# A change to a kernel

A Trainium2 kernel in Tile for eight cores. Each change is traced through the code before it is run; then its result is given, and at the end why.

## The inputs

From the reference program:

~~~python
D_MODEL = 1024
BATCH = 1
SEQ = 512
DEPTH = 1
SSM_EXPAND = 2
SSM_D_INNER = SSM_EXPAND * D_MODEL
SSM_HEAD_DIM = 64
SSM_N_HEADS = SSM_D_INNER // SSM_HEAD_DIM
SSM_N_GROUPS = 8
SSM_D_STATE = 128
SSM_CHUNK = 128
SSM_CONV_DIM = SSM_D_INNER + 2 * SSM_N_GROUPS * SSM_D_STATE
GDN_HEAD_K = 128
GDN_HEAD_V = 128
GDN_N_QK_HEADS = D_MODEL // GDN_HEAD_K
GDN_N_V_HEADS = 2 * GDN_N_QK_HEADS
GDN_KEY_DIM = GDN_N_QK_HEADS * GDN_HEAD_K
GDN_VAL_DIM = GDN_N_V_HEADS * GDN_HEAD_V
GDN_CHUNK = 64
GDN_CONV_DIM = 2 * GDN_KEY_DIM + GDN_VAL_DIM
CONV_K = 4
MLP_HIDDEN = 4 * D_MODEL
EPS = 1e-6
IN_SPLIT_SIZES = (SSM_D_INNER, SSM_CONV_DIM, SSM_N_HEADS, GDN_CONV_DIM, GDN_VAL_DIM,
                  GDN_N_V_HEADS, GDN_N_V_HEADS, D_MODEL, D_MODEL)
IN_PROJ_DIM = sum(IN_SPLIT_SIZES)
kernel_name = "hybrid_ssd_gdn_sandwich_adaln_block"
_first_inputs = setup_float32
_narrow_inputs = setup_float32
~~~

The reference program's inputs, by name, type and shape, before any split over the cores:

~~~text
x: bfloat16 [1, 512, 1024]
c: bfloat16 [1, 1024]
w_ada: bfloat16 [1, 1024, 6144]
b_ada: bfloat16 [1, 6144]
norm_mix_pre: bfloat16 [1, 1024]
norm_mix_post: bfloat16 [1, 1024]
w_in: bfloat16 [1, 1024, 14400]
ssm_conv_w: bfloat16 [1, 4, 4096]
ssm_conv_b: bfloat16 [1, 4096]
ssm_dt_bias: bfloat16 [1, 32]
ssm_A_log: bfloat16 [1, 32]
ssm_D: bfloat16 [1, 32]
ssm_norm_w: bfloat16 [1, 2048]
gdn_conv_w: bfloat16 [1, 4, 4096]
gdn_dt_bias: bfloat16 [1, 16]
gdn_A_log: bfloat16 [1, 16]
gdn_norm_w: bfloat16 [1, 128]
w_ssm_up: bfloat16 [1, 2048, 1024]
w_gdn_up: bfloat16 [1, 2048, 1024]
w_out: bfloat16 [1, 1024, 1024]
norm_mlp_pre: bfloat16 [1, 1024]
norm_mlp_post: bfloat16 [1, 1024]
w_mlp_up: bfloat16 [1, 1024, 4096]
w_mlp_down: bfloat16 [1, 4096, 1024]
~~~

## The kernel

This version passes the check below.

~~~python
import numpy as np
import ml_dtypes
import concourse.bass as bass
from concourse import mybir
BF = mybir.dt.bfloat16
F32 = mybir.dt.float32
U8 = mybir.dt.uint8
ACT = mybir.ActivationFunctionType
ALU = mybir.AluOpType
GROUPS = [list(range(8))]
EPS = 1e-6
S8 = ("core_a", "core_b", "hbm")
O_Z, O_X, O_B, O_C, O_DT = 0, 2048, 4096, 5120, 6144
O_Q, O_K, O_V, O_ZG, O_BG, O_AG, O_GS, O_GG = 6176, 7200, 8224, 10272, 12320, 12336, 12352, 13376
def input_shard_spec():
    return {
        "ssm_dt_bias": (None, S8), "ssm_A_log": (None, S8), "ssm_D": (None, S8),
        "gdn_dt_bias": (None, S8), "gdn_A_log": (None, S8), "ssm_norm_w": (None, S8),
        "w_mlp_up": (None, None, S8), "w_mlp_down": (None, S8, None),
    }
def _consts():
    i = np.arange(128)
    k, s = i[:, None], i[None, :]
    ident = (k == s)
    upper = (k <= s)
    lower = (k > s)
    ones = np.ones((128, 128))
    nstrict = -(k > s).astype(np.float32)
    em = np.zeros((128, 4, 2, 128))
    for r in range(8):
        for a in range(16):
            for t in range(4):
                for h in range(2):
                    em[r * 16 + a, t, h, h * 64 + t * 16 + a] = 1
    cb = np.concatenate([m.astype(np.float32) for m in (ident, upper, lower, ones, nstrict)] + [em.reshape(128, 1024)], 1)
    msk = np.zeros((128, 14, 128), np.uint8)
    for l in range(7):
        b = 1 << l
        m = ((k // b) % 2 == 1) & (s // b == k // b - 1)
        msk[:, 2 * l] = m
        msk[:, 2 * l + 1] = m.T
    pair = ((k % 64) == (s % 64)).astype(np.float32)
    half = np.zeros((128, 2, 128), np.float32)
    half[:, 0, :64] = 1
    half[:, 1, 64:] = 1
    cf = np.concatenate([ident.astype(np.float32), pair, half.reshape(128, 256)], 1).astype(np.float32)
    return cb.astype(ml_dtypes.bfloat16), msk.reshape(128, 14 * 128), cf
def kernel(tc, ins, outs):
    nc = tc.nc
    V, A, P, T = nc.vector, nc.scalar, nc.gpsimd, nc.tensor
    PW = nc.gpsimd
    out = outs[0]
    cb_np, msk_np, cf_np = _consts()
    cb_d = nc.inline_tensor(cb_np, name="cst_bf")
    mk_d = nc.inline_tensor(msk_np, name="cst_u8")
    cf_d = nc.inline_tensor(cf_np, name="cst_f32")
    pid = nc.sync.partition_id()
    pidg = nc.gpsimd.partition_id()
    with tc.sbuf_pool(name="ar", bufs=1) as AR, tc.sbuf_pool(name="w", bufs=1) as W, tc.sbuf_pool(name="sm", bufs=2) as SM, \
            tc.psum_pool(name="pa", bufs=3) as PA, tc.psum_pool(name="pb", bufs=3) as PB, tc.psum_pool(name="pc", bufs=2) as PC:
        S0 = 68 * 1024 + 256
        def at(off_kb, shape, dt, name):
            return AR.tile(shape, dt, name=name, offset=int(off_kb * 1024))
        def sat(off_kb, shape, dt, name):
            return AR.tile(shape, dt, name=name, offset=S0 + int(off_kb * 1024))
        def psa(dt=F32, n=512):
            return PA.tile([128, n], dt, name="psa", tag="psa")
        def psc(dt=F32, n=512):
            return PC.tile([128, n], dt, name="psc", tag="psc")
        def psb(dt=F32, n=512):
            return PB.tile([128, n], dt, name="psb", tag="psb")
        ctiny = W.tile([128, 8], F32, name="ctiny")
        V.memset(ctiny[:, 0:1], EPS)
        V.memset(ctiny[:, 1:2], 1.0)
        V.memset(ctiny[:, 2:6], -0.5)
        V.memset(ctiny[:, 6:7], EPS * EPS * 128)
        c_eps, c_one, c_mh, c_ee = ctiny[:, 0:1], ctiny[:, 1:2], ctiny[:, 2:6], ctiny[:, 6:7]
        xt = [at(12 + 2 * t, [128, 1024], BF, f"xt{t}") for t in range(4)]
        cT = W.tile([128, 8], BF, name="cT")
        wada = at(0, [128, 8, 3, 256], BF, "wada")
        bT = W.tile([128, 3, 2], BF, name="bT")
        mpre = W.tile([128, 8], BF, name="mpre")
        pida = nc.scalar.partition_id()
        def ada_load(j):
            nc.sync.dma_start(out=wada[:, :, j, :],
                              in_=ins["w_ada"][0][:, bass.ds(pid * 256 + j * 2048, 256)].rearrange("(k p) c -> p k c", p=128))
        def bada_load(j):
            nc.scalar.dma_start(out=bT[:, j, :], in_=ins["b_ada"][0, bass.ds(pida * 256 + j * 2048, 256)].rearrange("(h p) -> p h", p=128))
        nc.sync.dma_start(out=cT[:], in_=ins["c"][0].rearrange("(k p) -> p k", p=128))
        bada_load(0)
        cb = W.tile([128, cb_np.shape[1]], BF, name="cb")
        nc.scalar.dma_start(out=cb[:, 0:640], in_=cb_d[:, 0:640])
        nc.scalar.dma_start(out=mpre[:], in_=ins["norm_mix_pre"][0].rearrange("(k p) -> p k", p=128))
        A.preload_act_table_set("natural_log_exp_and_others")
        ada_load(0)
        for t in range(4):
            nc.sync.dma_start(out=xt[t][:], in_=ins["x"][0, t * 128:(t + 1) * 128, :])
        cf = W.tile([128, cf_np.shape[1]], F32, name="cf")
        ident, upper, lower, ones, nstrict = [cb[:, i * 128:(i + 1) * 128] for i in range(5)]
        em = cb[:, 640:1664].rearrange("p (i h m) -> p i h m", i=4, h=2)
        identf, pair = cf[:, 0:128], cf[:, 128:256]
        half = cf[:, 256:512].rearrange("p (h m) -> p h m", h=2)
        crow = W.tile([128, 128], BF, name="crow")
        rows = W.tile([128, 128], BF, name="rows")
        V.memset(crow[:], 0.0)
        P.memset(rows[:], 0.0)
        R_SCW, R_GCW, R_SCB = 0, 16, 32
        R_MPOST, R_LPRE, R_LPOST, R_SNW, R_GNW = 0, 8, 16, 24, 26
        scw, gcw = ins["ssm_conv_w"][0], ins["gdn_conv_w"][0]
        def two(src, n):
            return src.rearrange("t (b c) -> t b c", b=2)[:, :, bass.ds(pidg * n, n)]
        for r, n, src in (
                (R_GCW, 8, two(gcw[:, 0:2048], 128)),
                (R_GCW + 8, 8, gcw[:, bass.ds(pidg * 256 + 2048, 256)].rearrange("t (b c) -> t b c", b=2)),
                (R_SCW, 8, scw[:, bass.ds(pidg * 256, 256)].rearrange("t (b c) -> t b c", b=2)),
                (R_SCW + 8, 8, two(scw[:, 2048:4096], 128)),
                (R_SCB, 2, ins["ssm_conv_b"][0:1, bass.ds(pidg * 256, 256)].rearrange("o (a c) -> (o a) c", c=128)),
                (R_SCB + 2, 2, two(ins["ssm_conv_b"][0:1, 2048:4096], 128))):
            nc.gpsimd.dma_start(out=crow[r:r + n, :], in_=src)
        def conv_row(ti):
            return (R_SCW if ti < 4 else R_GCW) + ((ti % 4) // 2) * 8 + ti % 2
        vec = W.tile([128, 16], BF, name="vec")
        for off, n, nm in ((0, 2, "gdn_dt_bias"), (2, 4, "ssm_dt_bias"), (6, 2, "gdn_A_log"), (8, 4, "ssm_A_log")):
            nc.sync.dma_start(out=vec[:, off:off + n], in_=ins[nm][0:1, :].broadcast_to([128, n]))
        win = ins["w_in"][0]
        def wload(name, n, off, o):
            t = at(o, [128, 8, n], BF, name)
            nc.sync.dma_start(out=t[:], in_=win[:, bass.ds(pid * n + off, n)].rearrange("(k p) c -> p k c", p=128))
            return t
        wsm = at(20, [128, 8, 8], BF, "wsm")
        for o, n, off in ((0, 2, O_AG), (2, 4, O_DT), (6, 2, O_BG)):
            nc.sync.dma_start(out=wsm[:, :, o:o + n], in_=win[:, bass.ds(pid * n + off, n)].rearrange("(k p) c -> p k c", p=128))
        wk = wload("wk", 128, O_K, 20.25)
        wq = wload("wq", 128, O_Q, 22.25)
        wv = wload("wv", 256, O_V, 24.25)
        mk = W.tile([128, 14, 128], U8, name="mk")
        nc.sync.dma_start(out=mk[:], in_=mk_d[:, :].rearrange("p (a b) -> p a b", a=14))
        wB = wload("wB", 128, O_B, 28.25)
        wC = wload("wC", 128, O_C, 30.25)
        wx = wload("wx", 256, O_X, 32.25)
        nc.sync.dma_start(out=vec[:, 12:16], in_=ins["ssm_D"][0:1, :].broadcast_to([128, 4]))
        wz = wload("wz", 256, O_Z, 48)
        wzg = wload("wzg", 256, O_ZG, 52)
        ada_load(1)
        ada_load(2)
        wgs = wload("wgs", 128, O_GS, 56)
        wgg = wload("wgg", 128, O_GG, 58)
        nc.sync.dma_start(out=cb[:, 640:1664], in_=cb_d[:, 640:1664])
        nc.sync.dma_start(out=cf[:], in_=cf_d[:, :])
        xo = sat(22, [64, 1024], BF, "xo")
        nc.sync.dma_start(out=xo[:], in_=ins["x"][0, bass.ds(pid * 64, 64), :])
        for r, n, src in (
                (R_GNW, 1, ins["gdn_norm_w"][0:1, :]),
                (R_SNW, 2, ins["ssm_norm_w"][0].rearrange("(a c) -> a c", c=128)),
                (R_MPOST, 8, ins["norm_mix_post"][0].rearrange("(a c) -> a c", c=128)),
                (R_LPRE, 8, ins["norm_mlp_pre"][0].rearrange("(a c) -> a c", c=128)),
                (R_LPOST, 8, ins["norm_mlp_post"][0].rearrange("(a c) -> a c", c=128))):
            nc.sync.dma_start(out=rows[r:r + n, :], in_=src)
        wguB = W.tile([128, 8, 1024], BF, name="wguB")
        wguA = at(0, [128, 8, 1024], BF, "wguA")
        def wgu_load(t, q):
            for hf in range(2):
                nc.sync.dma_start(out=t[:, hf * 4:hf * 4 + 4, :], in_=ins["w_gdn_up"][0, q * 1024 + hf * 512:q * 1024 + hf * 512 + 512, :].rearrange("(k p) c -> p k c", p=128))
        wgu_load(wguB, 1)
        wguk = [wguA[:, k, :] for k in range(8)] + [wguB[:, k, :] for k in range(8)]
        def exchange(dst, src, stream=None, **kw):
            with tc.collective(replica_groups=GROUPS, shared_outs=[dst], sems=1, stream=stream) as cc:
                (recv,) = cc.sems
                inc = cc.remote_dma_broadcast_einops(dst, src, remote_sem=recv, **kw)
                cc.wait_inc(recv, inc, acquire=[dst])
        with tc.manual_schedule(engines={mybir.EngineType.PE, mybir.EngineType.Activation, mybir.EngineType.DVE, mybir.EngineType.Pool}):
            cs = SM.tile([128, 8], F32, name="cs")
            A.activation(cs[:], cT[:], ACT.Exp, scale=-1.0)
            V.tensor_scalar_add(cs[:], cs[:], 1.0)
            V.reciprocal(cs[:], cs[:])
            cact = SM.tile([128, 8], BF, name="cact")
            V.tensor_mul(cact[:], cs[:], cT[:])
            def mod_part(j0, n, name):
                ps = psb(F32, 8)
                for j in range(j0, j0 + n):
                    for hf in range(2):
                        c_ = (j - j0) * 2 + hf
                        for k in range(8):
                            T.matmul(ps[:, c_:c_ + 1], wada[:, k, j, hf * 128:hf * 128 + 128], cact[:, k:k + 1], start=k == 0, stop=k == 7)
                loc = W.tile([128, 2 * n], F32, name=name + "l")
                V.tensor_add(loc[:], ps[:, 0:2 * n], bT[:, j0:j0 + n, :].rearrange("p j h -> p (j h)"))
                full = W.tile([128, 8, 2 * n], F32, name=name)
                exchange(full[:], loc[:], repeat="R p f -> S p R f")
                return full
            hT = at(60, [128, 8, 512], BF, "hT")
            tps = [(psa if k < 2 else psc)(BF, 1024) for k in range(4)]
            xss = [SM.tile([128, 1], F32, name=f"ss{t}") for t in range(4)]
            xrs = [SM.tile([128, 1], F32, name=f"rs{t}") for t in range(4)]
            def x_sq(t):
                junk = sat(6 + 2 * t, [128, 1024], BF, f"junk{t}")
                if t % 2 == 0:
                    A.activation(junk[:], xt[t][:], ACT.Square, scale=1.0 / 32, accum_out=xss[t][:])
                else:
                    V.scalar_tensor_tensor(junk[:], xt[t][:], 1.0 / 1024, xt[t][:], ALU.mult, ALU.mult, accum_out=xss[t][:])
                P.tensor_scalar(xss[t][:], xss[t][:], EPS, 0.0, ALU.add, ALU.add)
                P.tensor_tensor(xrs[t][:], xss[t][:], c_mh[:, 0:1], ALU.pow)
            def x_tr(t):
                xn = sat(2 + 2 * (t % 2), [128, 1024], BF, f"xn{t}")
                V.tensor_scalar_mul(xn[:], xt[t][:], xrs[t][:])
                for k in range(8):
                    T.transpose(tps[k // 2][:, (k % 2) * 512 + t * 128:(k % 2) * 512 + t * 128 + 128], xn[:, k * 128:(k + 1) * 128], ident)
            modA = mod_part(0, 1, "modA")
            hps = psb()
            def heat(n):
                for _ in range(n):
                    T.matmul(hps[:], ident, cb[:, 0:512], start=True, stop=True)
            heat(8)
            x_sq(0)
            x_sq(1)
            x_sq(2)
            x_tr(0)
            x_sq(3)
            x_tr(1)
            x_tr(2)
            x_tr(3)
            heat(3)
            def bc(ap, n):
                return ap.unsqueeze(1).broadcast_to([128, n, ap.shape[-1]])
            eA = SM.tile([128, 6], F32, name="eA")
            A.activation(eA[:], vec[:, 6:12], ACT.Exp)
            sh1 = W.tile([128, 8], F32, name="sh1")
            S1 = W.tile([128, 8], F32, name="S1")
            V.scalar_tensor_tensor(S1[:], modA[:, 4:8, :].rearrange("p r h -> p (r h)"), 1.0, mpre[:], ALU.add, ALU.mult)
            V.tensor_copy(sh1[:], modA[:, 0:4, :].rearrange("p r h -> p (r h)"))
            def evict(k, act):
                src = tps[k // 2][:, (k % 2) * 512:(k % 2) * 512 + 512]
                if act:
                    A.activation(hT[:, k, :], src, ACT.Identity, bias=sh1[:, k:k + 1], scale=S1[:, k:k + 1])
                else:
                    V.tensor_scalar(hT[:, k, :], src, S1[:, k:k + 1], sh1[:, k:k + 1], ALU.mult, ALU.add)
            for k in (0, 1, 4):
                evict(k, True)
            for k in (2, 3, 6, 7, 5):
                evict(k, False)
            cr_ps = psb(BF, 128)
            T.transpose(cr_ps[:], crow[:], ident)
            cprm = W.tile([128, 128], BF, name="cprm")
            V.tensor_copy(cprm[:], cr_ps[:])
            cpb = W.tile([128, 4], F32, name="cpb")
            V.tensor_copy(cpb[:], cr_ps[:, R_SCB:R_SCB + 4])
            dg = at(36.25, [128, 8, 4, 128], BF, "dg")
            def mk_dg(ti, eng):
                r = conv_row(ti)
                cw = cprm[:, r:r + 8].rearrange("p (j b) -> p j b", b=2)[:, :, 0:1].broadcast_to([128, 4, 128])
                eng.tensor_tensor(dg[:, ti], bc(ident, 4), cw, ALU.mult)
            mk_dg(5, V)
            mk_dg(4, V)
            TT = sat(14, [128, 4, 2, 128], BF, "TT")
            RR = sat(16, [128, 4, 2, 128], BF, "RR")
            for g in range(2):
                V.tensor_copy(TT[:, 2 * g:2 * g + 2].rearrange("p c h l -> p (c h) l"), bc(ident, 4))
                V.tensor_copy(RR[:, 2 * g:2 * g + 2].rearrange("p c h l -> p (c h) l"), bc(ident, 4))
            def proj(wt, off):
                ps = psa()
                for i, k in enumerate((0, 2, 3, 1, 6, 7, 4, 5)):
                    T.matmul(ps[:], wt[:, k, off:off + 128], hT[:, k, :], start=i == 0, stop=i == 7)
                return ps
            coff = {"kT": 18, "qT": 19, "vT0": 20, "vT1": 21, "kn": 22, "qn": 23, "BT": 28, "CT": 29, "xT0": 30, "xT1": 31}
            def conv_in(ps, ti):
                ci = SM.tile([128, 516], BF, name="ci", bufs=3)
                V.memset(ci[:, 0:4], 0.0)
                if ti >= 4:
                    V.tensor_copy(ci[:, 4:516], ps[:])
                else:
                    A.copy(ci[:, 4:516], ps[:])
                return ci
            def conv_mm(ci, ti, name):
                p2 = psa()
                for j in range(4):
                    T.matmul(p2[:], dg[:, ti, j, :], ci[:, j + 1:j + 513], start=j == 0, stop=j == 3)
                return p2
            def conv_out(p2, ti, name):
                o = sat(coff[name], [128, 512], BF, name)
                if ti < 4:
                    A.activation(o[:], p2[:], ACT.Silu, bias=cpb[:, ti:ti + 1])
                else:
                    A.activation(o[:], p2[:], ACT.Silu)
                return o
            def conv(wt, off, ti, name):
                return conv_out(conv_mm(conv_in(proj(wt, off), ti), ti, name), ti, name)
            pk = proj(wk, 0)
            sps = psb()
            for c in range(4):
                for k in range(8):
                    T.matmul(sps[:, c * 8:c * 8 + 8], hT[:, k, c * 128:(c + 1) * 128], wsm[:, k, :], start=k == 0, stop=k == 7)
            pq = proj(wq, 0)
            sv = sps[:, 0:32].rearrange("p (c e) -> p c e", e=8)
            raw = SM.tile([128, 4, 6], F32, name="raw")
            V.tensor_tensor(raw[:], sv[:, :, 0:6], bc(vec[:, 0:6], 4), ALU.add)
            ax = SM.tile([128, 4, 6], F32, name="ax")
            V.scalar_tensor_tensor(ax[:], raw[:], -1.0, raw[:], ALU.mult, ALU.max)
            A.activation(ax[:], ax[:], ACT.Exp, scale=-1.0)
            A.activation(ax[:], ax[:], ACT.Ln, bias=c_one)
            sp = W.tile([128, 4, 6], F32, name="sp")
            V.scalar_tensor_tensor(sp[:], raw[:], 0.0, ax[:], ALU.max, ALU.add)
            av = W.tile([128, 4, 6], F32, name="av")
            V.scalar_tensor_tensor(av[:], sp[:], -1.0, bc(eA[:], 4), ALU.mult, ALU.mult)
            beta = W.tile([128, 4, 2], F32, name="beta")
            A.activation(beta[:], sv[:, :, 6:8], ACT.Exp, scale=-1.0)
            V.tensor_scalar_add(beta[:], beta[:], 1.0)
            V.reciprocal(beta[:], beta[:])
            avb = W.tile([128, 24], BF, name="avb")
            V.tensor_copy(avb[:, 0:8].rearrange("p (c h) -> p c h", h=2), av[:, :, 0:2])
            V.tensor_copy(avb[:, 8:24].rearrange("p (c h) -> p c h", h=4), av[:, :, 2:6])
            wps = psb()
            T.matmul(wps[:, 0:24], lower, avb[:], start=True, stop=True)
            T.matmul(wps[:, 24:48], upper, avb[:], start=True, stop=True)
            wsE = W.tile([128, 48], F32, name="wsE")
            A.activation(wsE[:], wps[:, 0:48], ACT.Exp)
            wsG, wsS = wsE[:, 0:8].rearrange("p (c h) -> p c h", h=2), wsE[:, 8:24].rearrange("p (c h) -> p c h", h=4)
            ecG = wsE[:, 24:32].rearrange("p (c h) -> p c h", h=2)
            ck = conv_in(pk, 5)
            DTg = sat(40, [128, 4, 2, 128], BF, "DTg")
            EBg = sat(42, [128, 4, 2, 128], BF, "EBg")
            DTs = sat(44, [128, 4, 4, 128], BF, "DTs")
            EBs = sat(48, [128, 4, 4, 128], BF, "EBs")
            DN = sat(0, [128, 4, 2, 128], BF, "DN")
            def masked(eng, t, mask, lo):
                eng.tensor_tensor(t[:], bc(mask, 8), avb[:, lo:lo + 8].unsqueeze(2).broadcast_to([128, 8, 128]), ALU.mult)
                return t
            def decay(dst, st, src, q, pool=psb):
                d = pool()
                T.matmul(d[:], st, src[:, q * 4:q * 4 + 4, :].rearrange("p a l -> p (a l)"), start=True, stop=True)
                A.activation(dst, d[:], ACT.Exp)
            fl = lambda t, c, n: t[:, c:c + n].rearrange("p c h l -> p (c h l)")
            aU = masked(V, sat(32, [128, 8, 128], BF, "aU"), upper, 0)
            aL = masked(P, sat(34, [128, 8, 128], BF, "aL"), lower, 0)
            mk_dg(6, P)
            mk_dg(7, P)
            p2k = conv_mm(ck, 5, "kT")
            cq = conv_in(pq, 4)
            p2q = conv_mm(cq, 4, "qT")
            pv0 = proj(wv, 0)
            kT = conv_out(p2k, 5, "kT")
            qT = conv_out(p2q, 4, "qT")
            def tok_sumsq(src, name):
                sq = SM.tile([128, 512], BF, name="sq")
                V.tensor_mul(sq[:], src[:], src[:])
                ps = psb(F32, 4)
                for c in range(4):
                    T.matmul(ps[:, c:c + 1], sq[:, c * 128:(c + 1) * 128], ones[:, 0:1], start=True, stop=True)
                o = W.tile([128, 4], F32, name=name)
                V.tensor_scalar_add(o[:], ps[:], EPS)
                return o
            ksq = tok_sumsq(kT, "ksq")
            rk2 = W.tile([128, 4], F32, name="rk2")
            V.reciprocal(rk2[:], ksq[:])
            rk1 = W.tile([128, 4], F32, name="rk1")
            P.tensor_tensor(rk1[:], ksq[:], c_mh, ALU.pow)
            def e2(ap):
                return ap.unsqueeze(2).broadcast_to([128, 4, 2])
            bk2 = W.tile([128, 4, 2], F32, name="bk2")
            V.tensor_tensor(bk2[:], beta[:], e2(rk2[:]), ALU.mult)
            NA = sat(2, [128, 4, 2, 128], BF, "NA")
            AT = sat(4, [128, 4, 2, 128], BF, "AT")
            QE = sat(6, [128, 4, 2, 128], BF, "QE")
            VB = sat(8, [128, 4, 2, 128], BF, "VB")
            KBE = sat(10, [128, 4, 2, 128], BF, "KBE")
            KD = sat(12, [128, 4, 2, 128], BF, "KD")
            def b2(ap, n=2):
                return ap.unsqueeze(1).broadcast_to([128, n, 128])
            def dmm(st, src, q, pool):
                d = pool()
                T.matmul(d[:], st, src[:, q * 4:q * 4 + 4, :].rearrange("p a l -> p (a l)"), start=True, stop=True)
                return d
            dN = [dmm(upper, aL, q, psb) for q in range(2)]
            for q in range(2):
                A.activation(fl(DN, 2 * q, 2), dN[q][:], ACT.Exp)
            kk = psc()
            for c in range(4):
                T.matmul(kk[:, c * 128:(c + 1) * 128], kT[:, c * 128:(c + 1) * 128], kT[:, c * 128:(c + 1) * 128], start=True, stop=True)
            kkm = SM.tile([128, 4, 128], BF, name="kkm", bufs=1)
            V.tensor_tensor(kkm[:], kk[:].rearrange("p (c l) -> p c l", c=4), bc(nstrict, 4), ALU.mult)
            for c in range(4):
                for h in range(2):
                    V.scalar_tensor_tensor(NA[:, c, h, :], DN[:, c, h, :], bk2[:, c, h:h + 1], kkm[:, c, :], ALU.mult, ALU.mult)
            qk = psc()
            for c in range(4):
                T.matmul(qk[:, c * 128:(c + 1) * 128], kT[:, c * 128:(c + 1) * 128], qT[:, c * 128:(c + 1) * 128], start=True, stop=True)
            for q in range(2):
                decay(fl(DTg, 2 * q, 2), lower, aU, q)
            for q in range(2):
                decay(fl(EBg, 2 * q, 2), ones, aU, q)
            qkm = sat(36, [128, 4, 128], BF, "qkm")
            V.tensor_tensor(qkm[:], qk[:].rearrange("p (c l) -> p c l", c=4), bc(upper, 4), ALU.mult)
            be2 = W.tile([128, 4, 2], F32, name="be2")
            P.tensor_tensor(be2[:], bk2[:], ecG, ALU.mult)
            bv = W.tile([128, 4, 2], F32, name="bv")
            P.tensor_tensor(bv[:], beta[:], e2(rk1[:]), ALU.mult)
            Dc = W.tile([128, 2], F32, name="Dc")
            for i in range(2):
                for hh in range(2):
                    P.tensor_copy(Dc[hh * 64:hh * 64 + 64, i:i + 1], vec[hh * 64:hh * 64 + 64, 12 + 2 * i + hh:13 + 2 * i + hh])
        aUs = [masked(P, sat(28 + 2 * i, [128, 8, 128], BF, f"aUs{i}"), upper, 8 + 8 * i) for i in range(2)]
        for ti in (2, 3, 0, 1):
            mk_dg(ti, P)
        for j in (1, 2):
            bada_load(j)
        modB = mod_part(1, 2, "modB")
        wgu_load(wguA, 0)
        wup = W.tile([128, 8, 512], BF, name="wup")
        nc.sync.dma_start(out=wup[:], in_=ins["w_mlp_up"][0].rearrange("(k p) c -> p k c", p=128))
        prob = lambda t, g: t[:, 2 * g:2 * g + 2].rearrange("p c h l -> p (c h) l")
        for l in range(7):
            for g in range(2):
                n_, t_, r_ = prob(NA, g), prob(TT, g), prob(RR, g)
                p1 = psb()
                p1v = p1[:].rearrange("p (a l) -> p a l", a=4)
                if l == 0:
                    V.copy_predicated(t_, b2(mk[:, 0, :], 4), n_)
                    for q in range(4):
                        T.matmul(p1v[:, q, :], n_[:, q, :], ident, start=True, stop=True)
                    V.copy_predicated(r_, b2(mk[:, 1, :], 4), p1v)
                    continue
                for q in range(4):
                    T.matmul(p1v[:, q, :], n_[:, q, :], r_[:, q, :], start=True, stop=True)
                pp = SM.tile([128, 4, 128], BF, name="pp")
                A.activation(pp[:], p1v, ACT.Copy)
                p2 = psb()
                p2v = p2[:].rearrange("p (a l) -> p a l", a=4)
                for q in range(4):
                    T.matmul(p2v[:, q, :], t_[:, q, :], pp[:, q, :], start=True, stop=True)
                if l < 6:
                    p3 = psb()
                    p3v = p3[:].rearrange("p (a l) -> p a l", a=4)
                    for q in range(4):
                        T.matmul(p3v[:, q, :], pp[:, q, :], t_[:, q, :], start=True, stop=True)
                V.copy_predicated(r_, b2(mk[:, 2 * l + 1, :], 4), p2v)
                if l < 6:
                    V.copy_predicated(t_, b2(mk[:, 2 * l, :], 4), p3v)
        qsq = tok_sumsq(qT, "qsq")
        V.tensor_scalar_mul(qsq[:], qsq[:], EPS * 128)
        with tc.manual_schedule(engines={mybir.EngineType.Activation}):
            for c in range(4):
                decay(fl(DTs, c, 1), lower, aUs[c // 2], c % 2, psc)
                decay(fl(EBs, c, 1), ones, aUs[c // 2], c % 2, psc)
            pv1 = proj(wv, 128)
            vT = [conv_out(conv_mm(conv_in(pv0, 6), 6, "vT0"), 6, "vT0")]
            vT.append(conv_out(conv_mm(conv_in(pv1, 7), 7, "vT1"), 7, "vT1"))
        for c in range(4):
            sl = slice(c * 128, (c + 1) * 128)
            V.tensor_tensor(AT[:, c], DTg[:, c], b2(qkm[:, c, :]), ALU.mult)
            tp = psc(BF, 384)
            T.transpose(tp[:, 0:128], kT[:, sl], ident)
            T.transpose(tp[:, 128:256], vT[0][:, sl], ident)
            T.transpose(tp[:, 256:384], vT[1][:, sl], ident)
            for h in range(2):
                if c > 0:
                    A.activation(KBE[:, c, h, :], tp[:, 0:128], ACT.Copy, scale=be2[:, c, h:h + 1])
                if c < 3:
                    A.activation(KD[:, c, h, :], tp[:, 0:128], ACT.Copy, scale=wsG[:, c, h:h + 1])
                A.activation(VB[:, c, h, :], tp[:, 128 + h * 128:256 + h * 128], ACT.Copy, scale=bv[:, c, h:h + 1])
        for c in range(1, 4):
            P.tensor_tensor(QE[:, c], EBg[:, c], b2(qT[:, c * 128:(c + 1) * 128]), ALU.mult)
        ST = [[W.tile([128, 128], BF, name=f"ST{h}_{i}") for i in range(2)] for h in range(2)]
        oT = [sat(24 + h, [128, 512], BF, f"oT{h}") for h in range(2)]
        for c in range(4):
            for h in range(2):
                if c > 0:
                    wp = psb(F32, 128)
                    T.matmul(wp[:], KBE[:, c, h, :], RR[:, c, h, :], start=True, stop=True)
                    wT = SM.tile([128, 128], BF, name="wT")
                    A.mul(wT[:], wp[:], -1.0)
                vp = psb(F32, 128)
                T.matmul(vp[:], RR[:, c, h, :], VB[:, c, h, :], start=True, stop=c == 0)
                if c > 0:
                    T.matmul(vp[:], wT[:], ST[h][c % 2][:], start=False, stop=True)
                vn = SM.tile([128, 128], BF, name="vn")
                V.tensor_copy(vn[:], vp[:])
                op = psb(F32, 128)
                if c > 0:
                    T.matmul(op[:], ST[h][c % 2][:], QE[:, c, h, :], start=True, stop=False)
                T.matmul(op[:], vn[:], AT[:, c, h, :], start=c == 0, stop=True)
                A.copy(oT[h][:, c * 128:(c + 1) * 128], op[:])
                if c < 3:
                    sp_ = psb(F32, 128)
                    T.matmul(sp_[:], KD[:, c, h, :], vn[:], start=True, stop=True)
                    nxt = ST[h][(c + 1) % 2]
                    if c == 0:
                        V.tensor_copy(nxt[:], sp_[:])
                    else:
                        V.scalar_tensor_tensor(nxt[:], ST[h][c % 2][:], EBg[:, c, h, 127:128], sp_[:], ALU.mult, ALU.add)
        pr_ps = psb(BF, 128)
        T.transpose(pr_ps[:], rows[:], ident)
        prm = W.tile([128, 128], F32, name="prm")
        V.tensor_copy(prm[:], pr_ps[:])
        BT = conv(wB, 0, 2, "BT")
        CT = conv(wC, 0, 3, "CT")
        xT = [conv(wx, 128 * i, i, f"xT{i}") for i in range(2)]
        Sst = [W.tile([128, 4, 64], BF, name=f"Sst{i}") for i in range(2)]
        ecl = W.tile([128, 4, 4, 1], BF, name="ecl")
        P.tensor_copy(ecl[:], EBs[:, :, :, 127:128])
        xds, xws, Bss = [], [], []
        for c in range(4):
            sl = slice(c * 128, (c + 1) * 128)
            cps = psc(F32, 128)
            T.matmul(cps[:], BT[:, sl], CT[:, sl], start=True, stop=True)
            cbm = SM.tile([128, 128], BF, name="cbm")
            V.tensor_mul(cbm[:], cps[:], upper)
            V.tensor_tensor(DTs[:, c], DTs[:, c], b2(cbm[:], 4), ALU.mult)
            if c > 0:
                P.tensor_tensor(EBs[:, c], EBs[:, c], b2(CT[:, sl], 4), ALU.mult)
        for c in range(4):
            sl = slice(c * 128, (c + 1) * 128)
            tp = psc(BF, 384)
            T.transpose(tp[:, 0:128], xT[0][:, sl], ident)
            T.transpose(tp[:, 128:256], xT[1][:, sl], ident)
            T.transpose(tp[:, 256:384], BT[:, sl], ident)
            xd = SM.tile([128, 4, 64], BF, name="xd", bufs=4)
            V.tensor_tensor(xd[:], tp[:, 0:256].rearrange("p (h q) -> p h q", h=4),
                            sp[:, c, 2:6].unsqueeze(2).broadcast_to([128, 4, 64]), ALU.mult)
            xds.append(xd)
            if c < 3:
                xw = SM.tile([128, 4, 64], BF, name="xw", bufs=3)
                V.tensor_tensor(xw[:], xd[:], wsS[:, c, :].unsqueeze(2).broadcast_to([128, 4, 64]), ALU.mult)
                xws.append(xw)
                Bs = SM.tile([128, 128], BF, name="Bs", bufs=3)
                A.copy(Bs[:], tp[:, 256:384])
                Bss.append(Bs)
        def ssd_chunk(c):
            sl = slice(c * 128, (c + 1) * 128)
            if c < 3:
                sps_ = psb(F32, 256)
                T.matmul(sps_[:], Bss[c][:], xws[c][:].rearrange("p h q -> p (h q)"), start=True, stop=True)
                nxt = Sst[(c + 1) % 2]
                pv = sps_[:].rearrange("p (h q) -> p h q", h=4)
                if c == 0:
                    A.copy(nxt[:], pv)
                else:
                    V.tensor_tensor(nxt[:], Sst[c % 2][:], ecl[:, c].broadcast_to([128, 4, 64]), ALU.mult)
                    V.tensor_tensor(nxt[:], nxt[:], pv, ALU.add)
            yp2 = psc(F32, 256)
            for i in range(2):
                yp = yp2[:, i * 128:i * 128 + 128]
                T.matmul(yp, dD[:, i, :], xT[i][:, sl], start=True, stop=False)
                for hh in range(2):
                    h = 2 * i + hh
                    o = yp[hh * 64:hh * 64 + 64, :]
                    T.matmul(o, xds[c][:, h, :], DTs[:, c, h, :], start=False, stop=c == 0)
                    if c > 0:
                        T.matmul(o, Sst[c % 2][:, h, :], EBs[:, c, h, :], start=False, stop=True)
            V.tensor_tensor(yz[:, :, sl], yp2[:].rearrange("p (i l) -> p i l", i=2), zs[:, :, sl], ALU.mult)
        def silu_proj(wt, dst):
            for i in range(2):
                ps = proj(wt, 128 * i)
                A.activation(dst[:, i, :], ps[:], ACT.Silu)
        ygs = W.tile([128, 8, 2, 64], BF, name="ygs")
        ygd = W.tile([128, 8, 2, 64], BF, name="ygd")
        gts = W.tile([128, 8, 2, 64], BF, name="gts")
        gdst = W.tile([128, 8, 2, 64], BF, name="gdst")
        fl3 = lambda t: t[:].rearrange("p r a t -> p r (a t)")
        v8 = lambda ap: ap.rearrange("p (s t) -> p s t", s=8)
        zs = sat(32, [128, 2, 512], BF, "zs")
        silu_proj(wz, zs)
        yz = sat(36, [128, 2, 512], BF, "yz")
        dD = SM.tile([128, 2, 128], BF, name="xw", bufs=3)
        for i in range(2):
            P.tensor_scalar(dD[:, i, :], ident, Dc[:, i:i + 1], 0.0, ALU.mult, ALU.add)
        for c in range(4):
            ssd_chunk(c)
        def rstd_bcast(ps, scale, extra):
            t = SM.tile([128, 4], F32, name="nt")
            if extra is None:
                V.tensor_scalar(t[:], ps[:], scale, EPS, ALU.mult, ALU.add)
            else:
                V.scalar_tensor_tensor(t[:], ps[:], scale, extra, ALU.mult, ALU.add)
            P.tensor_tensor(t[:], t[:], c_mh, ALU.pow)
            rb = psb()
            for c in range(4):
                dd = SM.tile([128, 128], BF, name="dd")
                if extra is None or c >= 2:
                    V.tensor_scalar_mul(dd[:], ident, t[:, c:c + 1])
                else:
                    A.mul(dd[:], ident, t[:, c:c + 1])
                T.matmul(rb[:, c * 128:(c + 1) * 128], ones, dd[:], start=True, stop=True)
            return rb
        sqs = sat(38, [128, 2, 512], BF, "sqs")
        V.tensor_mul(sqs[:], yz[:], yz[:])
        ps = psb(F32, 4)
        for c in range(4):
            for i in range(2):
                T.matmul(ps[:, c:c + 1], sqs[:, i, c * 128:(c + 1) * 128], ones[:, 0:1], start=i == 0, stop=i == 1)
        rb = rstd_bcast(ps, 1.0 / 256, None)
        yss = W.tile([128, 8, 2, 64], BF, name="yss")
        ysd = W.tile([128, 8, 2, 64], BF, name="ysd")
        for i in range(2):
            V.scalar_tensor_tensor(yss[:, :, i, :], v8(yz[:, i, :]), prm[:, R_SNW + i:R_SNW + i + 1], v8(rb[:]), ALU.mult, ALU.mult)
        exchange(fl3(ysd), fl3(yss), stream="s", rearrange="R p S f -> S p R f")
        zg = sat(26, [128, 2, 512], BF, "zg")
        silu_proj(wzg, zg)
        zws, gsq = [], []
        for h in range(2):
            zw = SM.tile([128, 512], BF, name="zw")
            V.tensor_scalar_mul(zw[:], zg[:, h, :], prm[:, R_GNW:R_GNW + 1])
            V.tensor_mul(zw[:], zw[:], oT[h][:])
            zws.append(zw)
            sq = SM.tile([128, 512], BF, name="sq")
            V.tensor_mul(sq[:], oT[h][:], oT[h][:])
            gsq.append(sq)
        for h in range(2):
            ps = psb(F32, 4)
            for c in range(4):
                T.matmul(ps[:, c:c + 1], gsq[h][:, c * 128:(c + 1) * 128], ones[:, 0:1], start=True, stop=True)
            rb = rstd_bcast(ps, 1.0 / 128, qsq[:])
            V.tensor_tensor(ygs[:, :, h, :], v8(zws[h][:]), v8(rb[:]), ALU.mult)
        exchange(fl3(ygd), fl3(ygs), stream="g", rearrange="R p S f -> S p R f")
        with tc.manual_schedule(engines={mybir.EngineType.Activation}):
            for i, w_ in enumerate((wgs, wgg)):
                ps = proj(w_, 0)
                th = sat(44 + i, [128, 512], BF, f"th{i}")
                A.activation(th[:], ps[:], ACT.Tanh, scale=0.5)
                V.tensor_scalar(gts[:, :, i, :], th[:].rearrange("p (s t) -> p s t", s=8), 0.5, 0.5, ALU.mult, ALU.add)
            A.preload_act_table_set("natural_log_exp_and_others")
        exchange(fl3(gdst), fl3(gts), stream="t", rearrange="R p S f -> S p R f")
        wsuq = [at(16 + 8 * q, [128, 4, 1024], BF, f"wsu{q}") for q in range(4)]
        wo = sat(0, [128, 8, 1024], BF, "wo")
        for hf in range(2):
            nc.sync.dma_start(out=wo[:, hf * 4:hf * 4 + 4, :], in_=ins["w_out"][0, hf * 512:hf * 512 + 512, :].rearrange("(k p) c -> p k c", p=128))
        def wsu_load(q):
            nc.sync.dma_start(out=wsuq[q][:], in_=ins["w_ssm_up"][0, q * 512:(q + 1) * 512, :].rearrange("(k p) c -> p k c", p=128))
        wsuk = [wsuq[k // 4][:, k % 4, :] for k in range(16)]
        wsu_load(0)
        wsu_load(1)
        wsu_load(2)
        wsu_load(3)
        v42 = lambda ap: ap.rearrange("p (r h) -> p r h", h=2)
        G1 = W.tile([128, 8], F32, name="G1")
        V.tensor_tensor(v42(G1[:]), modB[:, 0:4, 0:2], v42(prm[:, R_MPOST:R_MPOST + 8]), ALU.mult)
        sh2 = W.tile([128, 8], F32, name="sh2")
        V.tensor_copy(v42(sh2[:]), modB[:, 4:8, 0:2])
        S2 = W.tile([128, 8], F32, name="S2")
        V.scalar_tensor_tensor(v42(S2[:]), modB[:, 0:4, 2:4], 1.0, v42(prm[:, R_LPRE:R_LPRE + 8]), ALU.add, ALU.mult)
        xoT = W.tile([128, 8, 64], F32, name="xoT")
        xp = psa(BF, 512)
        for k in range(8):
            T.transpose(xp[:, k * 64:(k + 1) * 64], xo[:, k * 128:(k + 1) * 128], ident[0:64, 0:64])
        A.copy(xoT[:].rearrange("p k t -> p (k t)"), xp[:])
        def up_half(wt, src, q):
            ps = psa(F32, 256)
            for d in range(4):
                for k in range(16):
                    T.matmul(ps[:, d * 64:(d + 1) * 64], wt[k][:, (4 * q + d) * 128:(4 * q + d + 1) * 128], src[:, k // 2, k % 2, :], start=k == 0, stop=k == 15)
            return ps[:].rearrange("p (d t) -> p d t", d=4)
        mg = at(64, [128, 8, 64], F32, "mg")
        ms = at(66, [128, 8, 64], F32, "ms")
        mT = W.tile([128, 8, 64], BF, name="mT")
        qs = [slice(4 * q, 4 * q + 4) for q in range(2)]
        for q in range(2):
            V.tensor_tensor(ms[:, qs[q]], up_half(wsuk, ysd, q), gdst[:, qs[q], 0, :], ALU.mult)
        for q in range(2):
            V.tensor_tensor(mg[:, qs[q]], up_half(wguk, ygd, q), gdst[:, qs[q], 1, :], ALU.mult)
            V.tensor_add(mT[:, qs[q]], mg[:, qs[q]], ms[:, qs[q]])
        opv = []
        for q in range(2):
            ps = psa(F32, 256)
            for d in range(4):
                for k in range(8):
                    T.matmul(ps[:, d * 64:(d + 1) * 64], wo[:, k, (4 * q + d) * 128:(4 * q + d + 1) * 128], mT[:, k, :], start=k == 0, stop=k == 7)
            opv.append(ps[:].rearrange("p (d t) -> p d t", d=4))
        wdn = at(16, [128, 4, 1024], BF, "wdn")
        nc.sync.dma_start(out=wdn[:], in_=ins["w_mlp_down"][0].rearrange("(k p) c -> p k c", p=128))
        b64 = lambda ap: ap.unsqueeze(2).broadcast_to([128, 4, 64])
        bt4 = lambda ap: ap.unsqueeze(1).broadcast_to([128, 4, 64])
        def rms64(sqv, dt, name):
            ps = psb(F32, 64)
            for k in range(8):
                T.matmul(ps[:], ones, sqv[:, k, :], start=k == 0, stop=k == 7)
            A.activation(ps[:], ps[:], ACT.Ln, bias=c_eps, scale=1.0 / 1024)
            r = SM.tile([128, 64], dt, name=name)
            A.activation(r[:], ps[:], ACT.Exp, scale=-0.5)
            return r
        sq1 = SM.tile([128, 8, 64], BF, name="sq1")
        og = SM.tile([128, 8, 64], F32, name="og", bufs=1)
        for q in range(2):
            A.activation(sq1[:, qs[q]], opv[q], ACT.Square)
            V.tensor_tensor(og[:, qs[q]], opv[q], b64(G1[:, qs[q]]), ALU.mult)
        r1 = rms64(sq1, F32, "r1")
        x1 = W.tile([128, 8, 64], F32, name="x1")
        sq2 = SM.tile([128, 8, 64], BF, name="sq1")
        for q in range(2):
            V.tensor_tensor(og[:, qs[q]], og[:, qs[q]], bt4(r1[:]), ALU.mult)
            V.tensor_add(x1[:, qs[q]], og[:, qs[q]], xoT[:, qs[q]])
            A.activation(sq2[:, qs[q]], x1[:, qs[q]], ACT.Square)
        xs2 = SM.tile([128, 8, 64], F32, name="og", bufs=1)
        for q in range(2):
            V.tensor_tensor(xs2[:, qs[q]], x1[:, qs[q]], b64(S2[:, qs[q]]), ALU.mult)
        r2 = rms64(sq2, F32, "r1")
        h2 = W.tile([128, 8, 64], BF, name="h2")
        h2a = [sat(16 + 4 * q, [128, 8, 4, 64], BF, f"h2a{q}") for q in range(2)]
        for q in range(2):
            ks = slice(4 * q, 4 * q + 4)
            V.tensor_tensor(xs2[:, ks], xs2[:, ks], r2[:].unsqueeze(1).broadcast_to([128, 4, 64]), ALU.mult)
            V.tensor_tensor(h2[:, ks], xs2[:, ks], sh2[:, ks].unsqueeze(2).broadcast_to([128, 4, 64]), ALU.add)
            exchange(h2a[q][:].rearrange("p r k t -> p r (k t)"), h2[:, ks].rearrange("p k t -> p (k t)"), stream="gs"[q], repeat="R p f -> S p R f")
        G2 = W.tile([128, 8], F32, name="G2")
        V.tensor_tensor(v42(G2[:]), modB[:, 4:8, 2:4], v42(prm[:, R_LPOST:R_LPOST + 8]), ALU.mult)
        dgk = sat(40, [128, 8, 128], F32, "dgk")
        P.tensor_tensor(dgk[:], bc(identf, 8), G2[:].unsqueeze(2).broadcast_to([128, 8, 128]), ALU.mult)
        g2p = psa()
        for k in range(4):
            for hh in range(2):
                T.matmul(g2p[:, k * 128:(k + 1) * 128], half[:, hh, :], dgk[:, hh * 4 + k, :], start=hh == 0, stop=hh == 1)
        g2r = W.tile([128, 512], F32, name="g2r")
        A.copy(g2r[:], g2p[:])
        hps = psb()
        for _ in range(4):
            T.matmul(hps[:], h2[:, 0:2, :].rearrange("p k t -> p (k t)"), wdn[:, 0, 0:512], start=True, stop=True)
        hid = [sat(48 + m, [128, 512], BF, f"hid{m}") for m in range(4)]
        ups = [psa(), psa(), psa(), psb()]
        for q in range(2):
            for m in range(4):
                for k in range(4):
                    T.matmul(ups[m][:], wup[:, 4 * q + k, m * 128:(m + 1) * 128], h2a[q][:, :, k, :], start=q + k == 0, stop=q + k == 4)
        for m in range(4):
            ps = ups[m]
            rl = SM.tile([128, 512], BF, name="sq")
            A.activation(rl[:].rearrange("p (i s a) -> p s i a", i=4, s=8), ps[:].rearrange("p (s i a) -> p s i a", s=8, i=4), ACT.Relu)
            V.tensor_mul(hid[m][:], rl[:], rl[:])
        x1p = psb()
        for k in range(4):
            for hh in range(2):
                T.matmul(x1p[hh * 64:hh * 64 + 64, k * 128:(k + 1) * 128], x1[:, hh * 4 + k, :], identf, start=True, stop=True)
        x1r = W.tile([128, 512], F32, name="x1r")
        A.copy(x1r[:], x1p[:])
        dsrc = sat(24, [128, 4, 1024], BF, "dsrc")
        ddst = [sat(32 + 4 * q, [128, 2, 1024], BF, f"ddst{q}") for q in range(2)]
        fp = psb()
        for i in range(4):
            for n in range(2):
                ps = psa()
                for m in range(4):
                    lt = hid[m][:, i * 128:(i + 1) * 128]
                    T.matmul(ps[:], lt, wdn[:, m, n * 512:(n + 1) * 512], start=m == 0, stop=m == 3)
                if n == 0:
                    A.copy(dsrc[:, i, 0:512], ps[:])
                else:
                    V.tensor_copy(dsrc[:, i, 512:1024], ps[:])
            if i % 2:
                exchange(ddst[i // 2][:].rearrange("p i d -> p (i d)"), dsrc[:, i - 1:i + 1, :].rearrange("p i d -> p (i d)"), stream="gs"[i // 2], rearrange="R (S a) f -> S (R a) f")
        hp2 = psb()
        for _ in range(9):
            T.matmul(hp2[:], dsrc[:, 3, 896:1024], wdn[:, 0, 0:512], start=True, stop=True)
        for i in range(4):
            for hh in range(2):
                T.matmul(fp[:], em[:, i, hh, :], ddst[i // 2][:, i % 2, hh * 512:(hh + 1) * 512], start=i + hh == 0, stop=i + hh == 4)
        junk2 = SM.tile([128, 512], BF, name="sq")
        fs = SM.tile([128, 1], F32, name="fs")
        A.activation(junk2[:], fp[:], ACT.Square, accum_out=fs[:])
        fg = SM.tile([128, 8, 64], F32, name="og", bufs=1)[:].rearrange("p a b -> p (a b)")
        V.tensor_tensor(fg, fp[:], g2r[:], ALU.mult)
        f2 = psb(F32, 1)
        T.matmul(f2[:], pair, fs[:], start=True, stop=True)
        fr = SM.tile([128, 1], F32, name="fr")
        A.activation(fr[:], f2[:], ACT.Ln, bias=c_eps, scale=1.0 / 1024)
        A.activation(fr[:], fr[:], ACT.Exp, scale=-0.5)
        fo = W.tile([128, 512], BF, name="fo")
        fa = [sat(40 + 4 * q, [128, 8, 256], BF, f"fa{q}") for q in range(2)]
        ov = out[0].rearrange("(r t) (h f) -> h t r f", r=8, h=2)
        for q in range(2):
            cs_ = slice(256 * q, 256 * q + 256)
            V.scalar_tensor_tensor(fo[:, cs_], fg[:, cs_], fr[:], x1r[:, cs_], ALU.mult, ALU.add)
            exchange(fa[q][:], fo[:, cs_], stream="gs"[q], repeat="R p f -> S p R f")
        for q in range(2):
            cs_ = slice(256 * q, 256 * q + 256)
            nc.sync.dma_start(out=ov[0][:, :, cs_], in_=fa[q][0:64])
            nc.scalar.dma_start(out=ov[1][:, :, cs_], in_=fa[q][64:128])
~~~

## The check

Each version is built for the chip and then run in the instruction-level simulator with its race detector on. The run must end, and the outputs must be finite and agree with the reference within bounds. A version can fail by a data race, a semaphore race, a deadlock, NaN or inf, wrong values, a read of memory that it has not written, or a refusal by the build. The simulator fills memory that was never written with NaN and refuses most reads of bytes that still belong to an earlier tile. Tile gives a tile its slot at its first write; tiles of one tag take their slots in the order in which the code first writes them, while other ready work may be reordered; a deadlock over slots is found when the kernel is built. The race detector takes semaphore waits and drains, with what follows from them, as order. Queue order serves between TensorE's matmuls and transposes, except in the row-tile case below; on another engine it does not order a compute instruction's write after an earlier compute instruction's read, whatever the distance. It also counts as data races, when nothing orders them, two engines on one PSUM bank and 32-partition quadrant, reads included; two matmuls from different row tiles of one tiling mode into one bank and quadrant; and two Pool instructions in which different Q7 cores both read or both write the same 16 partitions, the cores being counted from each operand's start partition. A wait on an engine's compute instruction covers its earlier compute instructions. Most reads of SBUF or PSUM bytes last written under another tensor's name are refused, padding included.

## Change 1, to the kernel above

~~~diff
--- before.py
+++ after.py
@@ -241,6 +241,8 @@
             T.transpose(cr_ps[:], crow[:], ident)
             cprm = W.tile([128, 128], BF, name="cprm")
             V.tensor_copy(cprm[:], cr_ps[:])
+            cpf = W.tile([128, 32], F32, name="cpf")
+            V.tensor_copy(cpf[:], cr_ps[:, 0:32])
             cpb = W.tile([128, 4], F32, name="cpb")
             V.tensor_copy(cpb[:], cr_ps[:, R_SCB:R_SCB + 4])
             dg = at(36.25, [128, 8, 4, 128], BF, "dg")
@@ -397,7 +399,7 @@
                 for hh in range(2):
                     P.tensor_copy(Dc[hh * 64:hh * 64 + 64, i:i + 1], vec[hh * 64:hh * 64 + 64, 12 + 2 * i + hh:13 + 2 * i + hh])
         aUs = [masked(P, sat(28 + 2 * i, [128, 8, 128], BF, f"aUs{i}"), upper, 8 + 8 * i) for i in range(2)]
-        for ti in (2, 3, 0, 1):
+        for ti in (2, 3):
             mk_dg(ti, P)
         for j in (1, 2):
             bada_load(j)
@@ -489,9 +491,19 @@
         T.transpose(pr_ps[:], rows[:], ident)
         prm = W.tile([128, 128], F32, name="prm")
         V.tensor_copy(prm[:], pr_ps[:])
+        def conv_pool(wt, off, ti, name):
+            ci = conv_in(proj(wt, off), ti)
+            acc = sat(36 + 2 * ti, [128, 512], F32, f"pacc{ti}")
+            r = conv_row(ti)
+            P.tensor_scalar(acc[:], ci[:, 1:513], cpf[:, r:r + 1], 0.0, ALU.mult, ALU.add)
+            for j in range(1, 4):
+                tmp = SM.tile([128, 512], BF, name="zw")
+                P.tensor_scalar(tmp[:], ci[:, j + 1:j + 513], cpf[:, r + 2 * j:r + 2 * j + 1], 0.0, ALU.mult, ALU.add)
+                P.tensor_tensor(acc[:], acc[:], tmp[:], ALU.add)
+            return conv_out(acc, ti, name)
         BT = conv(wB, 0, 2, "BT")
         CT = conv(wC, 0, 3, "CT")
-        xT = [conv(wx, 128 * i, i, f"xT{i}") for i in range(2)]
+        xT = [conv_pool(wx, 128 * i, i, f"xT{i}") for i in range(2)]
         Sst = [W.tile([128, 4, 64], BF, name=f"Sst{i}") for i in range(2)]
         ecl = W.tile([128, 4, 4, 1], BF, name="ecl")
         P.tensor_copy(ecl[:], EBs[:, :, :, 127:128])
~~~

### Trace

1. The diff, in order.
 - Hunk 1: a new W tile `cpf`, [128,32] F32 (128 bytes per partition), filled on VectorE from PSUM tile `cr_ps[:, 0:32]`, between the `cprm` and `cpb` copies.
 - Hunk 2: `for ti in (2, 3)` drops the Pool `mk_dg` for ti 0 and 1, so `dg[:, 0]` and `dg[:, 1]` are no longer written.
 - Hunk 3: a new `conv_pool` uses `ci`, arena tiles `pacc0`/`pacc1` at `sat(36 + 2 * ti)`, tag "zw" of SM, and Pool instructions. `xT` now comes from it; one `psa` request per x tile (the `conv_mm` one) goes away.

2. Hunk 1: are all 32 columns written? `V.memset(crow[:], 0.0)` fills all of `crow`, then DMAs put rows 0..7 (SCW), 8..15, 16..23, 24..31 and 32..35. `T.transpose(cr_ps[:], crow[:], ident)` writes all 128 columns. The read of 0:32 is a bf16 PSUM read on VectorE; the Trainium skill's PSUM page allows any dtype for reads at element-aligned addresses. The output is F32 in SBUF. The copy sits among two other VectorE reads of the same tile, so no new engine enters that bank, and the slot's release gains one more VectorE reader. Closed.

3. Is there space for `cpf`? The arena's top is at 68.25 + 52 = 120.25 KiB, set by `hid3`. W is near 59 KiB, with `wguB` 16, `wup` 8 and six 2 KiB exchange tiles. SM is near 22 KiB. About 200 KiB against roughly 208 usable leaves room for 128 more bytes. `pacc1` ends at 68.25 + 40 = 108.25 KiB in the arena and "zw" is already [128,512] BF with two slots, so neither grows anything.

4. Hunk 2: who reads `dg[:, 0]` or `dg[:, 1]`? Only `conv_mm` reads `dg`, as `dg[:, ti, j, :]`. Its callers use ti 5, 4, 6, 7 and, through `conv`, ti 2 and 3 for `BT` and `CT`. With `xT` moved to `conv_pool`, no read with ti 0 or 1 is left. The later tenants `wsuq[2]` (32..40) and `wsuq[3]` (40..48) overlap `dg` (36.25..44.25), write before they read, and follow the release of `dg`. The removed Pool instructions carried no wait that another read relied on, since they read only `ident` and `cprm`, which the `mk_dg` calls before them on Pool read too.

5. Hunk 3, indices. For ti=0, `conv_row` gives 0 + (0//2)*8 + 0 = 0; taps use columns 0, 2, 4, 6. For ti=1 it gives 1; taps 1, 3, 5, 7. The old `mk_dg` viewed `cprm[:, r:r+8]` as (j b) with b=2 and took b=0, giving columns r, r+2, r+4, r+6. They are identical. The data windows are `ci[:, 1:513]` for tap 0 and `ci[:, j+1:j+513]` for 1..3, the same as in `conv_mm`; the last is 4:516, inside the 516 columns. `conv_in` writes 0:4 by memset and 4:516 by `A.copy`, so all is written.

6. Is each Pool operand legal? `P.tensor_scalar(acc, ci, cpf[:, r:r+1], 0.0, mult, add)` has SBUF operands only, an F32 per-partition scalar and an immediate. `acc` and `tmp` lie in SBUF. The PSUM result of `proj` is read by `A.copy`, never by Pool. `tensor_tensor` adds a BF tile to an F32 tile into F32, so the accumulation is kept in F32. All operands start at partition 0, so each Q7 core stays on its own 16 partitions and the shared-partition rule is not touched among these instructions.

7. Could `pacc0` at 36..38 or `pacc1` at 38..40 collide with another tenant? `qkm` is at 36..37: written in the scheduled block, last read by `V.tensor_tensor(AT[:, c], ...)`, earlier in code. `aL` ends at 36; `DTg` starts at 40. Later tenants are `yz` (36..38) and `sqs` (38..40). `yz` is written after matmuls that read `xT`, which is made by `conv_out(acc, ...)`, the last reader of each `pacc`; `sqs` is computed from `yz`. Then `ddst[1]` (36..40) is a remote destination, much later, behind `yz` and `sqs`. No cycle exists: readers of `qkm` need `DTg`, `qk` and `upper`, none of which comes from `pacc`.

8. Tag "zw": do six `tmp` tiles plus two `zw` tiles jam two slots? For ti=0, j=1 takes slot 0, j=2 slot 1, j=3 slot 0; for ti=1, slots 1, 0, 1; the later `zw` tiles take 0 and 1. Each `tmp` dies at the add that follows it. The later `zw` tiles come after all six in code, and nothing in the convolution depends on them. No deadlock.

9. Is slot reuse on Pool ordered, given that queue order does not cover a write after a read? For ti=0, the j=2 add reads `acc` written by the j=1 add, so it carries a wait on that add. The j=3 `tmp` write to slot 0 issues behind that wait, after the j=1 read of slot 0. The next write, ti=1 j=1 into slot 1, is in code behind the j=3 add, which waited on the j=2 add. If the scheduler interleaves the two chains, the release of each tile, which depends on all its accessors, still gives the wait. The in-place `acc` updates are same-element and each read-after-write gets its semaphore. The VectorE writes of `zw` follow Pool reads across engines, also by the release.

10. `ci` has three slots. `ci` of ti=0 and ti=1 are held until four Pool reads end, and they are the last two tiles of that tag, so nobody waits for them. `psa` sees fewer requests, in the same order otherwise.

11. Values: `conv_out` takes `acc` [128,512] F32, applies Silu with bias `cpb[:, 0]` or `cpb[:, 1]`, and writes BF `xT`. Rounding three of four products to bf16 costs about 2^-9 of each product, comparable with the bf16 output rounding. The consumers `xT[i][:, sl]` keep name and shape.

12. Weighing: no fault was met. The riskiest new access is the write of `pacc0` over the bytes of `qkm` and ahead of `yz`; it closes by `V.tensor_tensor(AT[:, c], DTg[:, c], b2(qkm[:, c, :]), ALU.mult)` before it and by `yz` depending on `xT` after it. A smaller risk is an unseen builder rule on mixed-dtype Pool adds. The forecast is that the version passes.

Verdict before the run: it passes the check (chance of passing: 88 in 100).

### Result

The version passed the check.

## Why change 1 passed

A near version deadlocked:

~~~text
concourse.bass_interp.DeadlockException: Deadlock detected!
Tile wdn_1787 (needed by I-1788, InstDMACopy from kernel.py::678) is waiting for a slot of tag 'offset=16384 bytes=8192 bufs=1 align_bytes=32' of pool 'ar' (bufs=1); all of that tag's slots are held by wsu0_1424.
Tile zw_1098 (needed by I-1099, InstTensorScalarPtr from kernel.py::501) is waiting for a slot of tag 'zw' (without tag= or offset=, a tile's tag is its name) of pool 'sm' (bufs=2); all of that tag's slots are held by zw_1092, zw_1095.
[cut]
~~~

From that version to this one:

~~~diff
--- before.py
+++ after.py
@@ -494,5 +494,5 @@
         def conv_pool(wt, off, ti, name):
             ci = conv_in(proj(wt, off), ti)
-            acc = sat(24 + 2 * ti, [128, 512], F32, f"pacc{ti}")
+            acc = sat(36 + 2 * ti, [128, 512], F32, f"pacc{ti}")
             r = conv_row(ti)
             P.tensor_scalar(acc[:], ci[:, 1:513], cpf[:, r:r + 1], 0.0, ALU.mult, ALU.add)
~~~

The easiest break was the arena offset of `acc` in `conv_pool`. In the near version `sat(24 + 2 * ti, ...)` put `pacc0`, 2 KiB, at 24..26, over `oT0` (24..25) and `oT1` (25..26). Those are still read later by `V.tensor_mul(zw[:], zw[:], oT[h][:])` and `V.tensor_mul(sq[:], oT[h][:], oT[h][:])`. So `pacc0` needed that product, and its `zw` tiles come after the six `tmp` tiles of the same two-slot tag.

The `tmp` tiles do not need `acc` to be written, but each is freed only by the add into it. The message fits: `zw_1098` waits for slots held by `zw_1092` and `zw_1095`, likely the j=3, j=1 and j=2 tiles of ti=0, in that order. The `wdn` wait on `wsu0` is likely downstream of it. The part of the message that is printed does not name `pacc0` or `oT`.

At 36..38 and 38..40 the only earlier tenant is `qkm` (36..37), whose last reader is `V.tensor_tensor(AT[:, c], DTg[:, c], b2(qkm[:, c, :]), ALU.mult)`, written before and independent of `xT`. `yz` and `sqs` come after. Deciding rule, from the check's text: a tile takes its slot at its first write, and one tag's tiles in code order.

On a chip. No chip run of this version is shown, and a pass in the simulator leaves that open.

The trace in hindsight. The forecast was right. Steps 7 and 8 decided it: step 7 names `qkm` as the earlier tenant and finds its last reader ahead of `conv_pool`, and step 8 finds that nothing in the convolution depends on the later `zw` tiles, which is the very dependence the near version had through `oT`. The "smaller risk" in step 12, an unseen builder rule on mixed-dtype Pool adds, was a guess; the pass settles that the build accepts these adds. Step 11's rounding estimate is settled only as far as the check's bounds.

To carry over. When a change places a new tile at a fixed arena offset, list the tenants of those bytes and find each one's last reader in code order. If that reader needs a slot of a tag that the new tile's own chain also fills, the slots can form a cycle.
